# A change to a kernel

A Trainium2 kernel in Tile. Each change is traced through the code before it is run; then its result is given, and at the end why.

## The inputs

From the reference program:

~~~python
D_MODEL = 2048
BATCH = 1
SEQ = 256
DEPTH = 1
CHUNK = 64
N_HEADS_M = 4
HEAD_DIM_M = 256
D_M = N_HEADS_M * HEAD_DIM_M
N_HEADS_SB = 8
HEAD_DIM_SB = 128
D_SB = N_HEADS_SB * HEAD_DIM_SB
CONV_W = 4
D_FF = 5632
D_PLE = 256
Q_BLOCK = 128
ALPHA = (2.0 * DEPTH) ** 0.25
BETA = (8.0 * DEPTH) ** -0.25
LN_EPS = 1e-5
NEG_BIG = -1e30
F_BIAS_LO = 3.0
F_BIAS_HI = 6.0
IN_COLS = 4 * D_M + 2 * N_HEADS_M + 3 * D_SB + 2 * D_MODEL
kernel_name = "hybrid_mlstm_stickbreaking_macaron_deepnorm"
_drawn_inputs = setup_inputs
def setup_inputs(seed: int = 0) -> dict:
    key = jax.random.key(seed)
    ks = jax.random.split(key, 24)
    f32 = jnp.float32
    def nrm(k, shape, scale):
        return jax.random.normal(k, shape, f32) * scale
    col_scale = jnp.concatenate([
        jnp.ones((2 * D_M,), f32), jnp.full((D_M,), BETA, f32),
        jnp.ones((D_M + 2 * N_HEADS_M + 2 * D_SB,), f32), jnp.full((D_SB,), BETA, f32),
        jnp.ones((2 * D_MODEL,), f32)])
    f_bias = jnp.linspace(F_BIAS_LO, F_BIAS_HI, N_HEADS_M, dtype=f32)
    b_gates_m = jnp.concatenate([nrm(ks[5], (DEPTH, N_HEADS_M), 0.1),
                                 f_bias[None, :] + nrm(ks[6], (DEPTH, N_HEADS_M), 0.1)], axis=-1)
    return {
        "x": nrm(ks[0], (BATCH, SEQ, D_MODEL), 1.0),
        "p": nrm(ks[1], (DEPTH, BATCH, SEQ, D_PLE), 1.0),
        "ffn1_w1": nrm(ks[2], (DEPTH, D_MODEL, D_FF), D_MODEL ** -0.5),
        "ffn1_w3": nrm(ks[3], (DEPTH, D_MODEL, D_FF), D_MODEL ** -0.5),
        "ffn1_w2": nrm(ks[4], (DEPTH, D_FF, D_MODEL), BETA * D_FF ** -0.5),
        "ln1_g": 1.0 + nrm(ks[7], (DEPTH, D_MODEL), 0.02),
        "ln1_b": nrm(ks[8], (DEPTH, D_MODEL), 0.02),
        "w_in": nrm(ks[9], (DEPTH, D_MODEL, IN_COLS), D_MODEL ** -0.5) * col_scale,
        "b_gates_m": b_gates_m,
        "conv_m": nrm(ks[10], (DEPTH, CONV_W, 2 * D_M), CONV_W ** -0.5),
        "norm_m": 1.0 + nrm(ks[11], (DEPTH, D_M), 0.02),
        "w_up_m": nrm(ks[12], (DEPTH, D_M, D_MODEL), BETA * D_M ** -0.5),
        "w_up_sb": nrm(ks[13], (DEPTH, D_SB, D_MODEL), BETA * D_SB ** -0.5),
        "w_out": nrm(ks[14], (DEPTH, D_MODEL, D_MODEL), BETA * D_MODEL ** -0.5),
        "ln2_g": 1.0 + nrm(ks[15], (DEPTH, D_MODEL), 0.02),
        "ln2_b": nrm(ks[16], (DEPTH, D_MODEL), 0.02),
        "ffn2_w1": nrm(ks[17], (DEPTH, D_MODEL, D_FF), D_MODEL ** -0.5),
        "ffn2_w3": nrm(ks[18], (DEPTH, D_MODEL, D_FF), D_MODEL ** -0.5),
        "ffn2_w2": nrm(ks[19], (DEPTH, D_FF, D_MODEL), BETA * D_FF ** -0.5),
        "ln3_g": 1.0 + nrm(ks[20], (DEPTH, D_MODEL), 0.02),
        "ln3_b": nrm(ks[21], (DEPTH, D_MODEL), 0.02),
        "w_ple_gate": nrm(ks[22], (DEPTH, D_MODEL, D_MODEL), D_MODEL ** -0.5),
        "w_ple_proj": nrm(ks[23], (DEPTH, D_PLE, D_MODEL), D_PLE ** -0.5),
    }
def setup_inputs(seed=0):
    import zlib
    import numpy as np
    out = dict(_drawn_inputs(seed))
    spreads = {}
    factors = {'ln1_g': 3.088,
     'ln1_b': 2.885,
     'norm_m': 8.0,
     'ln2_g': 3.022,
     'ln2_b': 3.196,
     'ln3_g': 3.201,
     'ln3_b': 3.073}
    for name, (base, spread) in spreads.items():
        noise = np.random.default_rng([zlib.crc32(name.encode()), seed]).standard_normal(out[name].shape)
        drawn = base * np.exp(spread * noise) if base else spread * noise
        out[name] = jnp.asarray(drawn.astype(out[name].dtype))
    for name, factor in factors.items():
        out[name] = (out[name] * factor).astype(out[name].dtype)
    return out
~~~

## The kernel

This version passes the check below. Parts that the changes do not touch are left out, as marked.

~~~python
import heapq
from contextlib import ExitStack
import concourse.bass as bass
import concourse.tile as tile
from concourse import mybir
from concourse._compat import with_exitstack
F32 = mybir.dt.float32
F32R = mybir.dt.float32r
ACT = mybir.ActivationFunctionType
ALU = mybir.AluOpType
P = 128
S = 256
TT = S // P
D = 2048
FF = 5632
HM, DM = 4, 256
HS, DS = 8, 128
PLE = 256
ALPHA = 2.0 ** 0.25
EPS = 1e-5
COL = 512
PAGES = 44
TEMP_BUFS = 6
FORMED = 8
SPARE = 2
RAW_FFN, RAW_MIX, RAW_EDGE, RAW_HELD = 16, 8, 4, 8
SPLIT_FFN, SPLIT_MIX, SPLIT_EDGE, SPLIT_HELD = 5, 4, 11, 8
EDGE = 8
PSUM_BUFS = 6
SKEW = 8
WARM2 = 2
TURN_GAP = 3.4
DELAY = {
# ... lines 34 to 38 left out
    def __init__(self):
        self.now = 0.0
        self.heap = []
        self.count = 0
        self.slots = []
    def spawn(self, gen, delay=0.0):
        self.count += 1
        heapq.heappush(self.heap, (self.now + delay, self.count, gen))
    def spaced(self, gen, delay, gap):
        due = self.now + delay
        for t in sorted(self.slots):
            if abs(t - due) < gap - 1e-9:
                due = t + gap
        self.slots = [t for t in self.slots if t > self.now - gap] + [due]
        self.spawn(gen, due - self.now)
    def step(self):
        due, _, gen = heapq.heappop(self.heap)
        try:
            delay = next(gen)
        except StopIteration:
            return
        self.count += 1
        heapq.heappush(self.heap, (max(due, self.now) + delay, self.count, gen))
    def run(self):
        while self.heap and self.heap[0][0] <= self.now + 1e-9:
            self.step()
    def until(self, ready):
        while not ready():
            assert self.heap, "nothing left to run"
            self.step()
class ActT:
    def __init__(self, alloc, forms=None, delay="form"):
        self.alloc, self.delay = alloc, delay
        self.forms, self.whole = forms, {}
        self.tiles = {}
        self.left = {}
        self.users = {}
    def get(self, c, tt):
        if (c, tt) not in self.tiles:
            self.tiles[c, tt] = self.alloc()
            self.left[c, tt] = 4
        return self.tiles[c, tt]
    def mark(self, c, tt, n):
        self.left[c, tt] -= n
    def planned(self, c, tt):
        self.users[c, tt] = self.users.get((c, tt), 0) + 1
    def used(self, c, tt):
        self.users[c, tt] -= 1
        return self.users[c, tt] == 0
    def ready(self, c, tt):
        return self.left.get((c, tt)) == 0
class Raw:
    def __init__(self, src, cols, plus=None):
        self.src, self.cols, self.plus, self.tile = src, cols, plus, None
class Weight:
    def __init__(self, raw, loads, frees, make=None, after=None):
        self.raw, self.loads, self.frees, self.make, self.after = raw, loads, frees, make, after
        self.cols, self.uses, self.index, self.made = raw.cols, 0, None, False
        self.then = None
class Unit:
    def __init__(self, tile, tt, acc, act, chunk, sub, start, stop, done):
        self.tile, self.cols, self.tt, self.acc = tile, tile.cols, tt, acc
        self.act, self.chunk, self.sub = act, chunk, sub
        self.start, self.stop, self.done = start, stop, done
        self.onto = False
        tile.uses += 1
        act.planned(chunk, tt)
class Boundary:
    def __init__(self, mixer):
        self.mixer = mixer
def weave(main, side):
    n = sum(isinstance(u, Unit) for u in main)
    out, at, seen = [], 0, 0
    for u in main:
        out.append(u)
        if isinstance(u, Unit):
            seen += 1
            while at < len(side) and at * n < seen * len(side):
                if side[at] is not None:
                    out.append(side[at])
                at += 1
    return out
def flat(pairs):
    return [u for p in pairs for u in p]
def skewed(pairs):
    return [p[0] for p in pairs] + [p[1] for p in pairs]
@with_exitstack
def kernel_body(
    ctx: ExitStack,
    tc: tile.TileContext,
    x, p, ffn1_w1, ffn1_w3, ffn1_w2, ln1_g, ln1_b, w_in, b_gates_m, conv_m, norm_m,
    w_up_m, w_up_sb, w_out, ln2_g, ln2_b, ffn2_w1, ffn2_w3, ffn2_w2, ln3_g, ln3_b,
    w_ple_gate, w_ple_proj, out,
):
    nc = tc.nc
    x, out = x[0], out[0]
    p = p[0, 0]
    w_in, w_out, w_up_m, w_up_sb = w_in[0], w_out[0], w_up_m[0], w_up_sb[0]
    consts = ctx.enter_context(tc.tile_pool(name="consts", bufs=1))
    res_pool = ctx.enter_context(tc.tile_pool(name="res", bufs=1))
    page_pool = ctx.enter_context(tc.tile_pool(name="page", bufs=PAGES))
    temp_pool = ctx.enter_context(tc.tile_pool(name="temp", bufs=TEMP_BUFS))
    small = ctx.enter_context(tc.tile_pool(name="small", bufs=4))
    ps_pool = ctx.enter_context(tc.tile_pool(name="ps", bufs=PSUM_BUFS, space=bass.MemoryType.PSUM))
    dram_pool = ctx.enter_context(tc.tile_pool(name="kept", bufs=1, space=bass.MemoryType.DRAM))
    seed_pool = ctx.enter_context(tc.tile_pool(name="seed", bufs=1, space=bass.MemoryType.PSUM))
    ctx.enter_context(tc.manual_schedule())
    seeded = [seed_pool.tile([P, COL], F32, name=f"seeded{k}") for k in range(2)]
    sched = Sched()
    temps = [0]
    def temp():
        sched.until(lambda: temps[0] < TEMP_BUFS)
        temps[0] += 1
        return temp_pool.tile([P, COL], F32, name="temp", tag="temp")
    def drop(n=1):
        temps[0] -= n
    def misc(shape):
        return ps_pool.tile(shape, F32, name="ms", tag="ps")
    def big(shape=(P, 1024)):
        return page_pool.tile(list(shape), F32, name="big", tag="page")
    pages, held = [0], [0]
    def act_tile():
        pages[0] += 1
        return page_pool.tile([P, 2, 4, P], F32R, name="actT", tag="page")
    tables = {ACT.Silu: "silu_and_others", ACT.Sigmoid: "sigmoid_and_others", ACT.Sqrt: "sqrt_and_others",
              ACT.Exp: "natural_log_exp_and_others", ACT.Ln: "natural_log_exp_and_others"}
    table = [None]
    def use_table(func):
        if func in tables and tables[func] != table[0]:
            table[0] = tables[func]
            nc.scalar.preload_act_table_set(table[0])
    def activate(out, in_, func, **kw):
        use_table(func)
        nc.scalar.activation(out, in_, func, **kw)
    ones = consts.tile([P, P], F32, name="ones")
    nc.vector.memset(ones[:], 1.0)
    ident = consts.tile([P, P], F32, name="ident")
    nc.gpsimd.affine_select(ident[:], ones[:], pattern=[[-1, P]], compare_op=ALU.is_equal,
                            fill=0.0, base=0, channel_multiplier=1)
    eps = consts.tile([P, 1], F32, name="eps")
    nc.vector.memset(eps[:], EPS)
    xres = [res_pool.tile([P, D], F32, name=f"xres{t}") for t in range(TT)]
    def load_x(c, t):
        cs = slice(c * COL, (c + 1) * COL)
        nc.sync.dma_start(out=xres[t][:, cs], in_=x[t * P:(t + 1) * P, cs])
    tri = consts.tile([P, P], F32, name="tri")
    nc.gpsimd.affine_select(tri[:], ones[:], pattern=[[-1, P]], compare_op=ALU.is_ge,
                            fill=0.0, base=0, channel_multiplier=1)
    def split_psum(hi, lo, ps):
        nc.scalar.copy(hi, ps)
        nc.vector.tensor_tensor(out=lo, in0=ps, in1=hi, op=ALU.subtract)
    def transposed(src, act, c, t):
        ps = misc([P, 4, P])
        for k in range(4):
            nc.tensor.transpose(ps[:, k], src[:, k * P:(k + 1) * P], ident[:])
        dst = act.get(c, t)
        nc.scalar.copy(dst[:, 0], ps[:])
        if act.forms:
            nc.scalar.copy(whole(act, c, t), ps.rearrange("q k s -> q (k s)"))
        nc.vector.tensor_tensor(out=dst[:, 1], in0=ps[:], in1=dst[:, 0], op=ALU.subtract)
        finished(act, c, t)
    def whole(act, c, t):
        if c not in act.whole:
            act.whole[c] = big()
            pages[0] += 1
        return act.whole[c][:, t * COL:(t + 1) * COL]
    def finished(act, c, t):
        act.mark(c, t, 4)
        if act.forms and all(act.ready(c, h) for h in range(TT)):
            sched.spawn(form_turn(act, c), DELAY[act.delay] + 3.0 * c)
    def form_turn(act, c):
        a = [act.whole[c][:, t * COL:(t + 1) * COL] for t in range(TT)]
        s12, s34 = temp(), temp()
        l, r = slice(0, 2 * P), slice(2 * P, 4 * P)
        nc.vector.tensor_tensor(out=s12[:, l], in0=a[1][:, l], in1=a[1][:, r], op=ALU.subtract)
        nc.vector.tensor_tensor(out=s12[:, r], in0=s12[:, l], in1=a[0][:, l], op=ALU.subtract)
        nc.vector.tensor_tensor(out=s34[:, l], in0=a[0][:, l], in1=a[1][:, l], op=ALU.subtract)
        nc.vector.scalar_tensor_tensor(out=s34[:, r], in0=a[0][:, r], scalar=-1.0, in1=s12[:, r],
                                       op0=ALU.mult, op1=ALU.subtract)
        yield 4.0
        pages[0] -= 1
        for h, src in enumerate((s12, s34)):
            dst = act.forms.get(c, h)
            split_psum(dst[:, 0], dst[:, 1], src.rearrange("q (k s) -> q k s", s=P))
            drop()
            act.forms.mark(c, h, 4)
    def rows_of(w, r, col0, cols):
        return Raw(w[r:r + 2 * P, col0:col0 + cols].rearrange("(k p) c -> p k c", p=P), cols)
    def plain(raw):
        return Weight(raw, [raw], [raw])
    def group(w, rows, col0, cols, act, done):
        accs = [{} for _ in range(TT)]
        pairs = []
        for i, r in enumerate(rows):
            tile = plain(rows_of(w, r, col0, cols))
            pairs.append([Unit(tile, t, accs[t], act, r // COL, r % COL // P,
                               i == 0, i == len(rows) - 1, done) for t in range(TT)])
        return pairs
    def seven(wa, wb, rows, col0, cols, act, done, grown=False):
        n = rows // (4 * P)
        banks = {k: {} for k in "XEBW"}
        def unit(m, i, tile, src, half, sub, bank, first):
            u = Unit(tile, half, banks[bank], src, i, sub, first and i == 0, i == n - 1,
                     lambda ps, t, m=m: done(m, banks))
            u.onto = not first
            return u
        def quarter(w, i, sub):
            return rows_of(w, (4 * i + sub) * P, col0, cols)
        def grow(raw, src):
            def load():
                nc.gpsimd.dma_start(out=raw.tile[:, :, :cols], in_=src.src, accum_op=ALU.add)
            return load
        def plus(a, b):
            def make():
                nc.vector.tensor_tensor(out=a.tile[:, :, :cols], in0=a.tile[:, :, :cols], in1=b.tile[:, :, :cols],
                                        op=ALU.add)
            return make
        one, five, six, two, four, seventh, third = [], [], [], [], [], [], []
        for i in range(n):
            t, b21 = quarter(wa, i, 0), quarter(wa, i, 2)
            w1, w5, w6 = Weight(t, [t], []), Weight(t, [], []), Weight(t, [], [])
            w1.then = grow(t, quarter(wb, i, 0))
            w5.then = grow(t, quarter(wb, i, 2))
            one.append(unit(1, i, w1, act, 0, 0, "X", True))
            five.append(unit(5, i, w5, act.forms, 0, 0, "E", True))
            six.append(unit(6, i, w6, act.forms, 0, 2, "B", False))
            b12, b22 = quarter(wb, i, 0), quarter(wb, i, 2)
            if grown:
                w6.then = grow(t, quarter(wa, i, 2))
                w2, w4 = Weight(b21, [b21], [b21]), Weight(t, [], [t])
                w3, w7 = Weight(b22, [b22], []), Weight(b22, [], [b22])
                w3.then = grow(b22, b12)
            else:
                w2, w4 = Weight(b21, [b21], []), Weight(t, [], [t, b21], plus(t, b21))
                w7, w3 = Weight(b12, [b12, b22], [b12], plus(b12, b22)), Weight(b22, [], [b22])
            two.append(unit(2, i, w2, act, 0, 2, "X", False))
            four.append(unit(4, i, w4, act, 1, 2, "E", False))
            seventh.append(unit(7, i, w7, act.forms, 1, 0, "W", False))
            third.append(unit(3, i, w3, act.forms, 1, 2, "B", False))
        if grown:
            rest = third[:1] + flat(zip(third[1:], seventh[:-1])) + seventh[-1:]
        else:
            rest = flat(zip(seventh, third))
        return one, five, six, two, four, rest
    def chained(parts):
        out = list(parts[0][0]) + [None] * FORMED
        for j, (_, five, six, two, four, rest) in enumerate(parts):
            ahead = list(parts[j + 1][0]) if j + 1 < len(parts) else []
            n = len(five)
            out += five + [None] * 3 + six + two[:1]
            for i in range(n):
                out += two[i + 1:i + 2] + four[i:i + 1] + (ahead[i - 2:i - 1] if i >= 2 else [])
            ahead = ahead[n - 2:]
            for i, u in enumerate(rest):
                out += [u] + ahead[i:i + 1]
        return out
    program = []
    def boundary(mixer):
        program.append(Boundary(mixer))
    class Norm:
        def __init__(self, g, b, act, alpha, delay, step, then=None):
            self.g_in, self.b_in, self.act, self.then = g, b, act, then
            self.alpha, self.delay, self.step = alpha, delay, step
            self.stats, self.left = {}, 8
        def load(self):
            use_table(ACT.Sqrt)
            self.g, self.b = [big(), big()], [big(), big()]
            pages[0] += 4
            for k in range(2):
                ks = slice(k * 1024, (k + 1) * 1024)
                nc.sync.dma_start(out=self.g[k][:], in_=self.g_in[ks].partition_broadcast(P))
                nc.sync.dma_start(out=self.b[k][:], in_=self.b_in[ks].partition_broadcast(P))
            raw = temp()
            n = D // P
            nc.sync.dma_start(out=raw[0:n, 0:P], in_=self.g_in.rearrange("(c q) -> c q", q=P))
            nc.sync.dma_start(out=raw[n:2 * n, 0:P], in_=self.b_in.rearrange("(c q) -> c q", q=P))
            sched.spawn(self.columns(raw, n), DELAY["gb"])
        def columns(self, raw, n):
            ps = misc([P, 2 * n])
            nc.tensor.transpose(ps[:], raw[0:2 * n, 0:P], ident[0:2 * n, 0:2 * n])
            self.gb = small.tile([P, 2, n], F32, name="gb", tag="gb", bufs=1)
            nc.vector.tensor_copy(out=self.gb[:], in_=ps.rearrange("q (a c) -> q a c", c=n))
            drop()
            return
            yield
        def chunk(self, t, c):
            if t not in self.stats:
                self.stats[t] = small.tile([P, 4, 6], F32, name="stats", tag="stats")
            nc.vector.bn_stats(out=self.stats[t][:, c], in_=xres[t][:, c * COL:(c + 1) * COL])
            if c == 3:
                sched.spawn(self.finish(t))
        def finish(self, t):
            mv = small.tile([P, 2], F32, name="mv", tag="mv")
            nc.vector.bn_aggr(out=mv[:], in_=self.stats[t][:])
            rstd = small.tile([P, 1], F32, name="rstd", tag="rstd")
            activate(rstd[:], mv[:, 1:2], ACT.Sqrt, bias=eps[:, 0:1])
            nc.vector.reciprocal(out=rstd[:], in_=rstd[:])
            held[0] = 1 + t
            for c in range(4):
                xs = xres[t][:, c * COL:(c + 1) * COL]
                nc.vector.tensor_scalar(out=xs, in0=xs, scalar1=mv[:, 0:1], scalar2=rstd[:, 0:1],
                                        op0=ALU.subtract, op1=ALU.mult)
                sched.spawn(self.turn(t, c), DELAY["ln_turn"] + DELAY["ln_step"] * c)
            return
            yield
        def turn(self, t, c):
            act = self.act
            ps = misc([P, 4, P])
            for k in range(4):
                nc.tensor.transpose(ps[:, k], xres[t][:, (4 * c + k) * P:(4 * c + k + 1) * P], ident[:])
            y = whole(act, c, t) if act.forms else temp()[:]
            for k in range(4):
                g, b = (self.gb[:, i, 4 * c + k:4 * c + k + 1] for i in range(2))
                activate(y[:, k * P:(k + 1) * P], ps[:, k], ACT.Identity, scale=g, bias=b)
            dst, y = act.get(c, t), y.rearrange("q (k s) -> q k s", s=P)
            nc.scalar.copy(dst[:, 0], y)
            yield DELAY["ln_low"]
            nc.vector.tensor_tensor(out=dst[:, 1], in0=y, in1=dst[:, 0], op=ALU.subtract)
            if not act.forms:
                drop()
            finished(act, c, t)
            self.left -= 1
            if self.left == 4 and held[0] == 1:
                held[0] = 2
            if self.left == 0:
                held[0] = 0
                sched.spawn(self.rows(), self.delay)
        def rows(self):
            for c in range(4):
                for t in range(TT):
                    xs = xres[t][:, c * COL:(c + 1) * COL]
                    gs = slice((c % 2) * COL, (c % 2 + 1) * COL)
                    g, b = self.g[c // 2][:, gs], self.b[c // 2][:, gs]
                    if self.alpha is None:
                        nc.vector.tensor_tensor(out=xs, in0=xs, in1=g, op=ALU.mult)
                        nc.vector.tensor_tensor(out=xs, in0=xs, in1=b, op=ALU.add)
                    else:
                        nc.vector.scalar_tensor_tensor(out=xs, in0=xs, scalar=self.alpha, in1=g,
                                                       op0=ALU.mult, op1=ALU.mult)
                        nc.vector.scalar_tensor_tensor(out=xs, in0=b, scalar=self.alpha, in1=xs,
                                                       op0=ALU.mult, op1=ALU.add)
                    yield self.step
            pages[0] -= 4
            if self.then:
                self.then()
    def scaled(xs):
        nc.gpsimd.tensor_scalar(out=xs, in0=xs, scalar1=ALPHA, scalar2=None, op0=ALU.mult)
    def ffn(w1, w3, w2, act, norm, skew=True, ahead=()):
        n = FF // COL
        hT = ActT(act_tile)
        def turn(src, c, t):
            transposed(src, hT, c, t)
            drop()
            return
            yield
        def up(c):
            s = {}
            def gate(ps, t):
                s[t] = temp()
                activate(s[t][:], ps, ACT.Silu)
            def hidden(ps, t):
                nc.vector.tensor_tensor(out=s[t][:], in0=ps, in1=s[t][:], op=ALU.mult)
                sched.spaced(turn(s[t], c, t), DELAY["h"] + 2.0 * t, TURN_GAP)
            return group(w1, range(0, D, 2 * P), c * COL, COL, act, gate), group(w3, range(0, D, 2 * P), c * COL, COL, act, hidden)
        def up7(c):
            s = {}
            def both(out, a, b, op):
                nc.vector.tensor_tensor(out=out, in0=a, in1=b, op=op)
# ... lines 407 to 430 left out
            def silu(out, src):
                activate(out[:], src, ACT.Silu)
                return
                yield
            def late(w):
                nc.vector.scalar_tensor_tensor(out=s[1][:], in0=w, scalar=-1.0, in1=s[1][:],
                                               op0=ALU.mult, op1=ALU.mult)
                sched.spaced(turn(s[1], c, 1), DELAY["h"], TURN_GAP)
                return
                yield
            return seven(w1, w3, D, c * COL, COL, act, done)
        def down(*chunks):
            pairs = []
            for g in range(D // COL):
                def add(ps, t, g=g):
                    xs = xres[t][:, g * COL:(g + 1) * COL]
                    nc.vector.scalar_tensor_tensor(out=xs, in0=ps, scalar=0.5, in1=xs,
                                                   op0=ALU.mult, op1=ALU.add)
                    if n - 1 in chunks:
                        norm.chunk(t, g)
                pairs += group(w2, [c * COL + r for c in chunks for r in (0, 2 * P)], g * COL, COL, hT, add)
            return pairs
        gate, hidden = zip(*(up(c) for c in (0, 5, 8)))
        program.extend((skewed(gate[0][:SKEW]) if skew else flat(gate[0][:SKEW])) + flat(gate[0][SKEW:]))
        rest, tail = down(9), down(10)
        main = flat(hidden[0] + gate[1] + down(0) + hidden[1] + down(1) + down(2) + down(5) + down(3) + gate[2] + down(4)
                    + hidden[2] + down(6) + down(7, 8))
        program.extend(main[:8] + weave(main[8:], chained([up7(c) for c in (1, 2, 3, 4, 6, 7, 9, 10)])))
        program.append(norm.load)
        program.extend(ahead)
        program.extend(flat(rest) + flat(tail[:-SKEW]) + skewed(tail[-SKEW:]))
        boundary(True)
    xT = ActT(act_tile, ActT(act_tile))
    def start(c, t):
        xs = xres[t][:, c * COL:(c + 1) * COL]
        transposed(xs, xT, c, t)
        scaled(xs)
        return
        yield
    x1T = ActT(act_tile, ActT(act_tile), "form1")
    norm1 = Norm(ln1_g[0], ln1_b[0], x1T, None, 30.0, 6.0, lambda: sched.spawn(spill(), 6.0))
    ffn(ffn1_w1[0], ffn1_w3[0], ffn1_w2[0], xT, norm1, skew=False, ahead=[lambda: mixer_setup()])
    st = {}
    flags = set()
    kept = [dram_pool.tile([P, D], F32, name=f"kept{t}") for t in range(TT)]
    def spill():
        for t in range(TT):
            nc.gpsimd.dma_start(out=kept[t][:], in_=xres[t][:])
        flags.add("spilt")
        return
        yield
    def refill():
        for c in range(4):
            for t in range(TT):
                cs = slice(c * COL, (c + 1) * COL)
                nc.sync.dma_start(out=xres[t][:, cs], in_=kept[t][:, cs])
        flags.add("refilled")
        return
        yield
    def mixer_setup():
# ... lines 491 to 496 left out
        st["cw"] = small.tile([P, 64], F32, name="cw", bufs=1)
        st["bi"] = small.tile([HM, 1], F32, name="bi", bufs=1)
        st["bf"] = small.tile([HM, 1], F32, name="bf", bufs=1)
# ... lines 500 to 502 left out
        def later():
            yield 12.0
            ps = misc([P, 64])
            nc.tensor.transpose(ps[:], raw[0:64, 0:P], ident[0:64, 0:64])
            nc.vector.tensor_copy(out=st["cw"][:], in_=ps[:])
            drop()
            flags.add("cw")
        sched.spawn(later())
    def wait(*names):
        while not all(f in flags for f in names):
            yield 0.6
    sq0 = 2 * DM * HM + 2 * DM * HM + 2 * HM
    def sb_columns(ps, t, first, count):
        for which in range(3):
            lo, hi = max(first, 8 * which), min(first + count, 8 * which + 8)
            if lo >= hi:
                continue
            name = ("sq", "sk", "sv")[which]
            src = ps[:, (lo - first) * DS:(hi - first) * DS]
            if which == 2:
                if (name, t) not in st:
                    st[name, t] = big()
                cs = slice((lo - 16) * DS, (hi - 16) * DS)
                nc.scalar.copy(st[name, t][:, cs], src)
                flags.update((name, t, h - 16) for h in range(lo, hi))
            else:
                stage = temp()
                nc.scalar.copy(stage[:, :(hi - lo) * DS], src)
                sched.spawn(sb_turn(name, t, stage, lo - 8 * which, hi - lo), DELAY["sbt"])
    def sb_turn(name, t, stage, h0, n):
        ps = misc([P, 4, P])
# ... lines 534 to 548 left out
    def gates_done(ps, t):
        stage_g[t] = small.tile([P, 2 * HM], F32, name="gst", tag="gst", bufs=2)
        nc.scalar.copy(stage_g[t][:], ps[:, 0:2 * HM])
        sb_columns(ps[:, 2 * HM:], t, 0, 2)
        if t == TT - 1:
            sched.spawn(gates(), DELAY["g0"])
    def gates():
        ps = misc([HM, 2, S])
# ... lines 557 to 577 left out
        ps = misc([P, 2, TT, HM])
# ... lines 579 to 581 left out
        st["a"] = small.tile([P, TT, HM], F32, name="aT", bufs=1)
        st["em"] = small.tile([P, TT, HM], F32, name="em", bufs=1)
        nc.vector.tensor_copy(out=st["a"][:], in_=ps[:, 0])
        activate(st["em"][:], ps[:, 1], ACT.Exp, scale=-1.0)
        flags.add("gates")
    def qk_done(which, g):
        stage = {}
        def done(ps, t):
            stage[t] = temp()
            nc.scalar.copy(stage[t][:], ps)
            if t == TT - 1:
                sched.spawn(conv(which, g, stage), DELAY["cv0"])
        return done
    def conv(which, g, stage):
        yield from wait("cw")
        for e in range(2):
# ... lines 598 to 603 left out
            if ("qk", h) not in st:
                st["qk", h] = page_pool.tile([P, 2, 2, S], F32, name="qk", tag="page")
            acc = temp().rearrange("q (k s) -> q k s", s=S)
            for k in range(2):
                b = 8 * which + 2 * h + k
                w = lambda j: st["cw"][:, j * 16 + b:j * 16 + b + 1]
                activate(acc[:, k], ps[:, k], ACT.Copy, scale=w(3))
                for j in range(3):
# ... lines 612 to 620 left out
    def v_done(g):
        def done(ps, t):
            st["v", t, g] = big()[:, 0:2 * (DM + 1)].rearrange("q (h d) -> q h d", d=DM + 1)
            nc.vector.memset(st["v", t, g][:, :, DM:], 1.0)
            nc.scalar.copy(st["v", t, g][:, :, 0:DM], ps.rearrange("q (h d) -> q h d", d=DM))
            flags.add(("v", t, g))
        return done
    def load_norm_m():
        st["nm"] = big()
        nc.sync.dma_start(out=st["nm"][:], in_=norm_m[0].partition_broadcast(P))
    def mo_done(g):
        def done(ps, t):
            if ("mo", t) not in st:
                st["mo", t] = big()
            cs = slice(g * COL, (g + 1) * COL)
            activate(st["mo", t][:, cs], ps, ACT.Sigmoid)
            nc.gpsimd.tensor_tensor(out=st["mo", t][:, cs], in0=st["mo", t][:, cs],
                                    in1=st["nm"][:, cs], op=ALU.mult)
            flags.add(("mo", t, g))
        return done
    ymT, ysbT = ActT(act_tile), ActT(act_tile)
    def diag(tl):
        return tl[:, 0:512].rearrange("q (a s) -> q a s", s=S)[:, :, 0:P]
    def mlstm(h):
        yield from wait("gates", ("qk", 0, h), ("qk", 1, h), ("v", 0, h // 2), ("v", 1, h // 2))
        d = temp()
        ps = misc([P, S])
        nc.tensor.matmul(ps[:], st["sel"][:, h], st["M"], start=True, stop=True)
        for s in range(2):
            activate(d[:, 256 * s:256 + P * s], ps[:, P * s:], ACT.Exp, scale=-1.0,
                                 bias=st["a"][:, s, h:h + 1])
        nc.gpsimd.affine_select(diag(d), diag(d), pattern=[[0, 2], [1, P]], compare_op=ALU.is_ge,
                                fill=0.0, base=0, channel_multiplier=-1)
        yield DELAY["m0"]
        q, k = st["qk", h][:, 0], st["qk", h][:, 1]
        ps = misc([P, 3 * P])
        for s in range(2):
            for b in range(2):
                nc.tensor.matmul(ps[:, 256 * s:256 + P * s], k[:, b, s * P:(s + 1) * P], q[:, b, s * P:],
                                 start=(b == 0), stop=(b == 1))
        nc.vector.scalar_tensor_tensor(out=d[:, 0:3 * P], in0=ps[:], scalar=DM ** -0.5, in1=d[:, 0:3 * P],
                                       op0=ALU.mult, op1=ALU.mult)
        yield DELAY["m1"]
        mv = small.tile([P, TT, 2], F32, name="hmv", tag="hmv")
        r = small.tile([P, TT], F32, name="hr", tag="hr")
        hs = temp().rearrange("q (t e) -> q t e", t=TT)
        for t in range(TT):
            ps = misc([P, DM + 1])
            for s in range(t + 1):
                off = s * 256 + (t - s) * P
                nc.tensor.matmul(ps[:], d[:, off:off + P], st["v", s, h // 2][:, h % 2], start=(s == 0), stop=(s == t))
            nc.vector.tensor_scalar(out=r[:, t:t + 1], in0=ps[:, DM:], scalar1=-1.0, scalar2=st["em"][:, t, h:h + 1],
                                    op0=ALU.mult, op1=ALU.max)
            nc.vector.tensor_tensor(out=r[:, t:t + 1], in0=ps[:, DM:], in1=r[:, t:t + 1], op=ALU.max)
            nc.vector.reciprocal(out=r[:, t:t + 1], in_=r[:, t:t + 1])
            activate(hs[:, t], ps[:, 0:DM], ACT.Copy, scale=r[:, t:t + 1])
            yield DELAY["m2"]
        drop()
        for t in range(TT):
            stats = small.tile([P, 6], F32, name="hst", tag="hst")
            nc.vector.bn_stats(out=stats[:], in_=hs[:, t])
            nc.vector.bn_aggr(out=mv[:, t], in_=stats[:])
        rstd = small.tile([P, TT, 1], F32, name="hrs", tag="hrs")
        activate(rstd[:], mv[:, :, 1:2], ACT.Sqrt, bias=eps[:, 0:1])
        yield DELAY["m3"]
        yield from wait(("mo", 0, h // 2), ("mo", 1, h // 2))
        nc.vector.reciprocal(out=rstd[:], in_=rstd[:])
        for t in range(TT):
            nc.vector.tensor_scalar(out=hs[:, t], in0=hs[:, t], scalar1=mv[:, t, 0:1], scalar2=rstd[:, t],
                                    op0=ALU.subtract, op1=ALU.mult)
            nc.vector.tensor_tensor(out=hs[:, t], in0=hs[:, t], in1=st["mo", t][:, h * DM:(h + 1) * DM], op=ALU.mult)
        yield DELAY["m4"]
        for t in range(TT):
            ps = misc([P, 2, P])
            for b in range(2):
                nc.tensor.transpose(ps[:, b], hs[:, t, b * P:(b + 1) * P], ident[:])
            dst = ymT.get(h // 2, t)
            bs = slice(2 * (h % 2), 2 * (h % 2) + 2)
            split_psum(dst[:, 0, bs], dst[:, 1, bs], ps[:])
            ymT.mark(h // 2, t, 2)
        drop()
    def stick(h):
        yield from wait(*[(n, t, h) for n in ("sq", "sk", "sv") for t in range(TT)])
        q, k = st["sq", "T", h // 4][:, h % 4], st["sk", "T", h // 4][:, h % 4]
        ps = misc([P, 3 * P])
        for s in range(2):
            nc.tensor.matmul(ps[:, 256 * s:256 + P * s], k[:, s * P:(s + 1) * P], q[:, s * P:], start=True, stop=True)
        z, sp = temp(), temp()
        n = slice(0, 3 * P)
        activate(z[:, n], ps[:], ACT.Copy, scale=DS ** -0.5)
        activate(sp[:, n], ps[:], ACT.Abs, scale=DS ** -0.5)
        activate(sp[:, n], sp[:, n], ACT.Exp, scale=-1.0)
        activate(sp[:, n], sp[:, n], ACT.Ln, bias=ones[:, 0:1])
        yield DELAY["s0"]
        nc.vector.scalar_tensor_tensor(out=sp[:, n], in0=z[:, n], scalar=0.0, in1=sp[:, n], op0=ALU.max, op1=ALU.add)
        nc.gpsimd.affine_select(diag(sp), diag(sp), pattern=[[0, 2], [1, P]], compare_op=ALU.is_gt,
                                fill=0.0, base=0, channel_multiplier=-1)
        yield DELAY["s1"]
        ps = misc([P, 3 * P])
        nc.tensor.matmul(ps[:], tri[:], sp[:, n], start=True, stop=False)
        nc.tensor.matmul(ps[:, P:2 * P], ones[:], sp[:, 2 * P:3 * P], start=False, stop=True)
        nc.vector.tensor_tensor(out=z[:, n], in0=z[:, n], in1=ps[:], op=ALU.subtract)
        activate(z[:, n], z[:, n], ACT.Exp)
        nc.gpsimd.affine_select(diag(z), diag(z), pattern=[[0, 2], [1, P]], compare_op=ALU.is_gt,
                                fill=0.0, base=0, channel_multiplier=-1)
        drop()
        yield DELAY["s2"]
        ps = misc([P, S])
        for s in range(2):
            nc.tensor.matmul(ps[:, P * s:], st["sv", s][:, h * DS:(h + 1) * DS], z[:, 256 * s:256 + P * s],
                             start=(s == 0), stop=(s == 1))
        for t in range(TT):
            dst = ysbT.get(h // 4, t)
            split_psum(dst[:, 0, h % 4], dst[:, 1, h % 4], ps[:, t * P:(t + 1) * P])
            ysbT.mark(h // 4, t, 1)
        drop()
    def in_sequence(gens):
        for g in gens:
            yield from g
    def columns(col0, cols, done):
        return flat(group(w_in, range(0, D, 2 * P), col0, cols, x1T, done))
    head = group(w_in, range(0, D, 2 * P), 0, COL, x1T, qk_done(0, 0))
    program.extend(skewed(head[:SKEW]) + flat(head[SKEW:]))
    program.extend(columns(4096, 2 * HM + 2 * DS, gates_done))
    main = columns(1024, COL, qk_done(1, 0))
    for g in range(2):
        if g:
            main += columns(COL, COL, qk_done(0, 1)) + columns(1024 + COL, COL, qk_done(1, 1))
        else:
            main.append(load_norm_m)
        main += columns(2048 + g * COL, COL, v_done(g))
        main.append(lambda g=g: sched.spawn(in_sequence([mlstm(2 * g), mlstm(2 * g + 1)])))
        main += columns(3072 + g * COL, COL, mo_done(g))
    for first, n in ((2, 4), (8, 4), (16, 4), (6, 2), (12, 4), (20, 4)):
        main += columns(sq0 + first * DS, n * DS, lambda ps, t, f=first, n=n: sb_columns(ps, t, f, n))
        if first == 16:
            main.append(lambda: [sched.spawn(in_sequence([stick(a), stick(a + 2), stick(a + 4), stick(a + 6)]))
                                 for a in (0, 1)])
    mergedT = ActT(act_tile)
    ga0 = sq0 + 3 * HS * DS
    gt = {}
    def gates7(g):
        def place(t, half):
            if (g, t) not in gt:
                assert g > 1 or "spilt" in flags
                gt[g, t] = xres[t][:, g * 1024:(g + 1) * 1024] if g < 2 else big()[:]
            return gt[g, t][:, half * COL:(half + 1) * COL]
        def done(m, banks):
            ps = {k: v["ps"][:] for k, v in banks.items() if v}
            if m == 5:
                e = temp()
                nc.scalar.copy(e[:], ps["E"])
                banks["B"]["ps"], banks["W"]["ps"] = seeded
                nc.vector.tensor_tensor(out=banks["B"]["ps"][:], in0=ps["X"], in1=e[:], op=ALU.subtract)
                drop()
            elif m == 6:
                nc.scalar.copy(banks["W"]["ps"][:], ps["B"])
            elif m == 4:
                nc.scalar.copy(place(1, 0), ps["E"])
            elif m == 2:
                sched.spawn(gate(0, 0, ps["X"], 1.0), DELAY["silu"])
            elif m == 7:
                c = place(1, 0)
                nc.vector.tensor_tensor(out=c, in0=ps["W"], in1=c, op=ALU.add)
                sched.spawn(gate(1, 0, c, 1.0), DELAY["silu"])
            elif m == 3:
                sched.spawn(gate(0, 1, ps["B"], -1.0))
                sched.spawn(gate(1, 1, ps["W"], -1.0))
        def gate(t, half, src, sign):
            activate(place(t, half), src, ACT.Sigmoid, scale=sign)
            flags.add(("gate", g, half, t))
            return
            yield
        return seven(w_in[:, ga0:ga0 + D], w_in[:, ga0 + D:ga0 + 2 * D], D, g * COL, COL, x1T, done)
    def up_done(g, half):
        def done(ps, t):
            sched.until(lambda: ("gate", g, half, t) in flags)
            a = gt[g, t][:, half * COL:(half + 1) * COL]
            nc.vector.tensor_tensor(out=a, in0=ps, in1=a, op=ALU.mult)
            if half:
                m = gt[g, t][:, 0:COL]
                nc.vector.tensor_tensor(out=m, in0=m, in1=a, op=ALU.add)
                if g == 3:
                    sched.spawn(merge_turn(g, t), DELAY["mt"])
        return done
    def merge_turn(g, t):
        transposed(gt[g, t], mergedT, g, t)
        return
        yield
    def ups(g, half):
        if half:
            return flat(group(w_up_sb, range(0, HS * DS, 2 * P), g * COL, COL, ysbT, up_done(g, 1)))
        return flat(group(w_up_m, range(0, HM * DM, 2 * P), g * COL, COL, ymT, up_done(g, 0)))
    for half in range(2):
        for g in range(3):
            main += ups(g, half)
    program.extend(weave(main, chained([gates7(g) for g in range(4)])))
    program.append(lambda: [sched.spawn(merge_turn(g, t), 1.0 + 2.0 * g + t) for g in range(3) for t in range(TT)])
    program.append(lambda: sched.spawn(refill(), 14.0))
    program.extend(ups(3, 0) + ups(3, 1))
    x2T = ActT(act_tile, ActT(act_tile))
    norm2 = Norm(ln2_g[0], ln2_b[0], x2T, ALPHA, 24.0, 5.0)
    def out_done(g):
        def done(ps, t):
            xs = xres[t][:, g * COL:(g + 1) * COL]
            assert "refilled" in flags
            nc.vector.scalar_tensor_tensor(out=xs, in0=xs, scalar=ALPHA, in1=ps, op0=ALU.mult, op1=ALU.add)
            norm2.chunk(t, g)
        return done
    for g in range(4):
        pairs = group(w_out, range(0, D, 2 * P), g * COL, COL, mergedT, out_done(g))
        if g == 3:
            program.extend(flat(pairs[:-SKEW]) + skewed(pairs[-SKEW:]))
        else:
            program.extend(flat(pairs))
        if g == 1:
            program.append(norm2.load)
    boundary(False)
    x3T = ActT(act_tile)
    norm3 = Norm(ln3_g[0], ln3_b[0], x3T, None, 6.0, 2.6)
    ffn(ffn2_w1[0], ffn2_w3[0], ffn2_w2[0], x2T, norm3)
    pT = ActT(act_tile)
    proj = {}
    def load_p():
        for t in range(TT):
            raw = temp()
            nc.sync.dma_start(out=raw[:, 0:PLE], in_=p[t * P:(t + 1) * P])
            sched.spawn(turn_p(raw, t), 8.0)
    def turn_p(raw, t):
        ps = misc([P, 2, P])
        for k in range(2):
            nc.tensor.transpose(ps[:, k], raw[:, k * P:(k + 1) * P], ident[:])
        dst = pT.get(0, t)
        split_psum(dst[:, 0, 0:2], dst[:, 1, 0:2], ps[:])
        pT.mark(0, t, 4)
        drop()
        return
        yield
    def proj_done(g):
        def done(ps, t):
            if (g // 2, t) not in proj:
                proj[g // 2, t] = big()
            nc.scalar.copy(proj[g // 2, t][:, (g % 2) * COL:(g % 2 + 1) * COL], ps)
        return done
    def ple_done(c0, n):
        def done(ps, t):
            cs = slice(c0, c0 + n)
            y = temp()[:, :n]
            activate(y, ps, ACT.Sigmoid)
            nc.vector.tensor_tensor(out=y, in0=y, in1=proj[c0 // 1024, t][:, c0 % 1024:c0 % 1024 + n], op=ALU.mult)
            nc.vector.tensor_tensor(out=y, in0=y, in1=xres[t][:, cs], op=ALU.add)
            nc.sync.dma_start(out=out[t * P:(t + 1) * P, cs], in_=y)
            drop()
        return done
    at = len(program) - 24
    program.insert(at, load_p)
    for g in range(4):
        program.extend(flat(group(w_ple_proj[0], range(0, PLE, 2 * P), g * COL, COL, pT, proj_done(g))))
    for c0, n in ((0, COL), (512, COL), (1024, COL), (1536, 256), (1792, 256)):
        pairs = group(w_ple_gate[0], range(0, D, 2 * P), c0, n, x3T, ple_done(c0, n))
        program.extend(flat(pairs) if c0 else skewed(pairs[:SKEW]) + flat(pairs[SKEW:]))
    def warm(n):
        ps = misc([P, P])
        for _ in range(n):
            nc.tensor.matmul(ps[:], ones[:], ones[:], start=True, stop=True)
    for ps in seeded:
        for k in range(4):
            nc.tensor.matmul(ps[:, k * P:(k + 1) * P], ones[:], ones[:], start=k == 0, stop=k == 3)
    weights, edges = [], []
    for u in program:
        if isinstance(u, Boundary):
            edges.append((len(weights), u.mixer))
        elif isinstance(u, Unit) and u.tile.index is None:
            u.tile.index = len(weights)
            weights.append(u.tile)
    raws = [r for w in weights for r in w.loads]
    splits = {}
    pos = {"load": 0, "split": 0, "at": 0, "raw": 0}
    def mixing():
        j = pos["split"]
        return held[0] or any(-EDGE <= j - e < EDGE for e, _ in edges) or [m for e, m in edges if e <= j][-1:] == [True]
    def limits(j):
        if held[0]:
            return RAW_HELD, SPLIT_HELD if held[0] == 2 else 0
        if any(-EDGE <= j - e < EDGE for e, _ in edges):
            return RAW_EDGE, SPLIT_EDGE
        mixer = [m for e, m in edges if e <= j][-1:] == [True]
        return (RAW_MIX, SPLIT_MIX) if mixer else (RAW_FFN, SPLIT_FFN)
    def pieces(j):
        return [slice(0, 1), slice(1, 2)] if j == 0 else [slice(0, 2)]
    def loads(most=len(raws)):
        while (pos["load"] < most and pos["raw"] < (4 if pos["at"] < 6 else limits(pos["split"])[0])
               and (mixing() or pages[0] + pos["raw"] + 2 * max(limits(pos["split"])[1], len(splits)) < PAGES - SPARE)):
            j = pos["load"]
            r = raws[j]
            r.tile = page_pool.tile([P, 2, COL], F32, name="raw", tag="page")
            for ks in pieces(j):
                nc.sync.dma_start(out=r.tile[:, ks, :r.cols], in_=r.src[:, ks])
                if j == 0 and ks.start == 0:
                    load_x(0, 1)
            if r.plus is not None:
                nc.gpsimd.dma_start(out=r.tile[:, :, :r.cols], in_=r.plus, accum_op=ALU.add)
            pos["load"] += 1
            pos["raw"] += 1
    def make(j):
        if j >= len(weights):
            return
        w = weights[j]
        if w.after is not None and w.after.index >= pos["split"]:
            return
        if w.make and not w.made and all(r.tile is not None for r in w.loads):
            w.make()
            w.made = True
    def split_one():
        j = pos["split"]
        w = weights[j]
        make(j)
        assert w.made or not w.make
        r = w.raw.tile[:, :, :w.cols]
        splits[j] = [page_pool.tile([P, 2, COL], F32R, name="split", tag="page") for _ in range(2)]
        hi, lo = (h[:, :, :w.cols] for h in splits[j])
        for ks in pieces(j):
            nc.scalar.copy(hi[:, ks], r[:, ks])
            make(j + 1)
            if weights[min(j + 1, len(weights) - 1)].made or not weights[min(j + 1, len(weights) - 1)].make:
                make(j + 2)
            nc.vector.tensor_tensor(out=lo[:, ks], in0=r[:, ks], in1=hi[:, ks], op=ALU.subtract)
        if w.then:
            w.then()
        pos["split"] += 1
        pos["raw"] -= len(w.frees)
        for r in w.frees:
            r.tile = None
        loads()
    def splits_due():
        most = pos["at"] + 3 if pos["at"] < 8 else len(weights)
        while pos["split"] < most and len(splits) < limits(pos["split"])[1]:
            split_one()
    for c in range(4):
        if c == 0:
            load_x(0, 0)
            loads(1)
        for t in range(TT):
            if c:
                load_x(c, t)
            sched.spawn(start(c, t), max(0.01 * t, 5.2 * c + 1.3 * t - 2.6))
        loads(2 * c + 2)
    sched.run()
    split_one()
    sched.now = 0.02
    sched.run()
    splits_due()
    warm(WARM2)
    for u in program:
        if isinstance(u, Boundary):
            continue
        if not isinstance(u, Unit):
            u()
            continue
        sched.until(lambda: u.act.ready(u.chunk, u.tt))
        j = u.tile.index
        pos["at"] = max(pos["at"], j)
        while pos["split"] <= j:
            split_one()
        if u.start:
            u.acc["ps"] = ps_pool.tile([P, COL], F32, name="mm", tag="ps")
        ps = u.acc["ps"][:, :u.cols]
        a, w = u.act.tiles[u.chunk, u.tt], splits[j]
        for k in range(2):
            hi, lo = a[:, 0, u.sub + k], a[:, 1, u.sub + k]
            first, last = u.start and k == 0, u.stop and k == 1
            nc.tensor.matmul(ps, hi, w[0][:, k, :u.cols], start=first, stop=False, skip_group_check=u.onto)
            nc.tensor.matmul(ps, hi, w[1][:, k, :u.cols], start=False, stop=False, skip_group_check=u.onto)
            nc.tensor.matmul(ps, lo, w[0][:, k, :u.cols], start=False, stop=last, skip_group_check=u.onto)
# ... lines 995 to 998 left out
        if u.act.used(u.chunk, u.tt):
            pages[0] -= 1
        if u.stop:
            u.done(ps, u.tt)
# ... lines 1003 to 1005 left out
_INS = ["x", "p", "ffn1_w1", "ffn1_w3", "ffn1_w2", "ln1_g", "ln1_b", "w_in", "b_gates_m", "conv_m", "norm_m",
        "w_up_m", "w_up_sb", "w_out", "ln2_g", "ln2_b", "ffn2_w1", "ffn2_w3", "ffn2_w2", "ln3_g", "ln3_b",
        "w_ple_gate", "w_ple_proj"]
_OUTS = [((1, S, D), "float32")]
def kernel(**inputs):
# ... lines 1011 to 1015 left out
    for name in _INS:
        a = np.ascontiguousarray(inputs[name])
        arrays[f"in_{name}_dram"] = a
        args.append(nc.dram_tensor(f"in_{name}_dram", a.shape, mybir.dt.from_np(a.dtype), kind="ExternalInput").ap())
    for i, (shape, dtype) in enumerate(_OUTS):
        dt = mybir.dt.from_np(np.dtype(dtype))
        args.append(nc.dram_tensor(f"out_{i}_dram", shape, dt, kind="ExternalOutput").ap())
# ... lines 1023 to 1027 left out
~~~

## The check

Each version is built for the chip and then run in the instruction-level simulator with its race detector on. The run must end, and the outputs must be finite and agree with the reference within bounds. A version can fail by a data race, a semaphore race, a deadlock, NaN or inf, wrong values, a read of memory that it has not written, or a refusal by the build. The simulator fills memory that was never written with NaN and refuses most reads of bytes that still belong to an earlier tile. Tile gives a tile its slot at its first write; tiles of one tag take their slots in the order in which the code first writes them, while other ready work may be reordered; a deadlock over slots is found when the kernel is built.

## Change 1, to the kernel above

~~~diff
--- before.py
+++ after.py
@@ -156,7 +156,7 @@
         return ps_pool.tile(shape, F32, name="ms", tag="ps")
     def big(shape=(P, 1024)):
         return page_pool.tile(list(shape), F32, name="big", tag="page")
-    pages, held = [0], [0]
+    pages, held, room = [0], [0], [RAW_MIX, SPLIT_MIX]
     def act_tile():
         pages[0] += 1
         return page_pool.tile([P, 2, 4, P], F32R, name="actT", tag="page")
@@ -293,6 +293,8 @@
                 out += [u] + ahead[i:i + 1]
         return out
     program = []
+    def rooms(*n):
+        return lambda: room.__setitem__(slice(0, len(n)), n)
     def boundary(mixer):
         program.append(Boundary(mixer))
     class Norm:
@@ -742,18 +744,20 @@
     head = group(w_in, range(0, D, 2 * P), 0, COL, x1T, qk_done(0, 0))
     program.extend(skewed(head[:SKEW]) + flat(head[SKEW:]))
     program.extend(columns(4096, 2 * HM + 2 * DS, gates_done))
-    main = columns(1024, COL, qk_done(1, 0))
+    main = [rooms(10)] + columns(1024, COL, qk_done(1, 0)) + [rooms(9)]
     for g in range(2):
         if g:
-            main += columns(COL, COL, qk_done(0, 1)) + columns(1024 + COL, COL, qk_done(1, 1))
+            main += [rooms(10)] + columns(COL, COL, qk_done(0, 1)) + [rooms(8)] + columns(1024 + COL, COL, qk_done(1, 1))
         else:
             main.append(load_norm_m)
         main += columns(2048 + g * COL, COL, v_done(g))
         main.append(lambda g=g: sched.spawn(in_sequence([mlstm(2 * g), mlstm(2 * g + 1)])))
         main += columns(3072 + g * COL, COL, mo_done(g))
+    main.append(rooms(11))
     for first, n in ((2, 4), (8, 4), (16, 4), (6, 2), (12, 4), (20, 4)):
         main += columns(sq0 + first * DS, n * DS, lambda ps, t, f=first, n=n: sb_columns(ps, t, f, n))
         if first == 16:
+            main.append(rooms(9))
             main.append(lambda: [sched.spawn(in_sequence([stick(a), stick(a + 2), stick(a + 4), stick(a + 6)]))
                                  for a in (0, 1)])
     mergedT = ActT(act_tile)
@@ -811,10 +815,12 @@
         if half:
             return flat(group(w_up_sb, range(0, HS * DS, 2 * P), g * COL, COL, ysbT, up_done(g, 1)))
         return flat(group(w_up_m, range(0, HM * DM, 2 * P), g * COL, COL, ymT, up_done(g, 0)))
+    main.append(rooms(8))
     for half in range(2):
         for g in range(3):
             main += ups(g, half)
     program.extend(weave(main, chained([gates7(g) for g in range(4)])))
+    program.append(rooms(10, 6))
     program.append(lambda: [sched.spawn(merge_turn(g, t), 1.0 + 2.0 * g + t) for g in range(3) for t in range(TT)])
     program.append(lambda: sched.spawn(refill(), 14.0))
     program.extend(ups(3, 0) + ups(3, 1))
@@ -905,7 +911,7 @@
         if any(-EDGE <= j - e < EDGE for e, _ in edges):
             return RAW_EDGE, SPLIT_EDGE
         mixer = [m for e, m in edges if e <= j][-1:] == [True]
-        return (RAW_MIX, SPLIT_MIX) if mixer else (RAW_FFN, SPLIT_FFN)
+        return room if mixer else (RAW_FFN, SPLIT_FFN)
     def pieces(j):
         return [slice(0, 1), slice(1, 2)] if j == 0 else [slice(0, 2)]
     def loads(most=len(raws)):
~~~

### Trace

1. Hunks in order.
- Hunk 1: adds the Python list `room = [RAW_MIX, SPLIT_MIX]` = [8, 4]. No tile.
- Hunk 2: `rooms(*n)` returns a callable that overwrites `room[0:len(n)]`.
- Hunk 3: puts `rooms(10)`, `rooms(9)`, `rooms(10)`, `rooms(8)`, `rooms(11)`, `rooms(9)` into `main`.
- Hunk 4: `rooms(8)` before the `ups`; `rooms(10, 6)` after the woven block.
- Hunk 5: `limits` returns `room` in the mixer. This touches the number of live `raw` and `split` tiles under tag "page" (44 slots).

2. No engine instruction, operand, shape or semaphore is added. Only the emission point of `page_pool.tile(... name="raw")`, its `nc.sync.dma_start`, and `split_one` moves. PAGES stays 44, each page 4096 bytes per partition, so pool space is unchanged.

3. Do the callables disturb the program? `weave` counts `n = sum(isinstance(u, Unit) for u in main)` and advances `seen` only on Units, so the interleave with the `chained` side list is as before. The main loop runs `if not isinstance(u, Unit): u()`. Slice assignment of the tuple (10,) to `slice(0, 1)` leaves [10, 4]; `rooms(10, 6)` gives [10, 6]. `limits(...)[0]` and `[1]` index a list as well as a tuple. `at = len(program) - 24` counts from the end of ffn2, after all insertions. `edges` counts weights only. Closed.

4. Does earlier loading read wrong data? `seven` chains on one raw tile `t`: `w1.then = grow(t, ...)`, `w5.then`, and `plus(t, b21)`. These are emitted inside `split_one` in weight order, and `make` requires `all(r.tile is not None for r in w.loads)`. `make(j + 1)` and `make(j + 2)` are called per split index; `w4` has empty loads, so its timing depends on j only. `w7` has loads [b12, b22]; more raws ahead only makes them present sooner, and `plus(b12, b22)` writes b12, which no other weight reads. Deeper splitting (6) is active only over plain `group` weights. Values are untouched.

5. The remaining question is slots. In `loads` the guard is `mixing() or pages[0] + ... < PAGES - SPARE`, so in the mixer the page count is not tested at all; `pos["raw"] < limits(...)[0]` is the only cap. Mixer `big()` tiles are not counted in `pages`. Does any new level push live pages beyond 44 where the holders' readers sit behind the blocked write? `tc.manual_schedule()` is on and same-tag tiles are first written in code order, so an overrun at one program point can be a cycle. The live set is therefore counted at each point.

6. Fixed cost. x1T: 4 chunks × 2 = 8 pages, live until the last `columns` unit. x1T.forms: 8 pages, live until `seventh`/`third` of gates7(3). Splits: 4 × 2 = 8. Sum 24, leaving 20 for raws plus mixer tiles. The `whole` tiles are released after `form_turn`.

7. Pace of the weave. Main units: qk 4 × 16 = 64, v 32, mo 32, sb 96, ups 6 × 8 = 48, total 272. Side: n = 2048/512 = 4, seven lists × 4 = 28 units per part, 112 units, plus 8 + 4 × 3 = 20 Nones, 132 entries. Part 0 occupies entries 0–42, part 1 43–73, part 2 74–104, part 3 105–131. Main unit s corresponds to entry 0.485·s.

8. Calibration on the old level, raw 8, at the second mlstm pair (main 96–128). Live: qk four heads until mlstm 0/1 finish (up to 4), v four (two dying), mo 2, nm 1, sq 1, ymT up to 4, norm1 g and b 4 until `rows` ends (early, since `"spilt"` must precede gates7(0) m == 4). A realistic peak is qk 2–4, v 2–4, mo 2, nm 1, sq 1, ymT 2: 10 to 14. With 24 + 8 that gives 42 to 46. The top value 46 exceeds 44, so qk 4 and v 4 likely do not both hold in passing code: mlstm 0/1 have likely released part by then. This region keeps raw 8 up to `rooms(11)`.

9. New levels.
- `rooms(10)`, main 0–16: mixer tiles are qk 2, sq staging pages (lines of `sb_turn` left out; the printed use `st["sq", "T", h // 4]` suggests one per four heads), norm1 g, b 4, and `whole` up to 4 while forms are being made. 24 + 10 + 2 + 1 + 4 = 41 with `whole` gone; during forming, forms grow as `whole` shrinks (2 gained, 1 lost per chunk), so the sum stays at or below about 42.
- `rooms(9)`, main 16–48: qk 2, sq 1, nm 1, v 2, mo 2, g/b up to 4, ymT up to 2: 24 + 9 + 14 = 47 at worst, 43 once g and b are released. The old level would give 46 at worst, which the passing code makes unlikely, so g and b likely leave before mo and ymT arrive.
- `rooms(10)`, main 48–64: qk 2 + 2 new, sq 1, nm 1, v 2, mo 2, ymT 0–2. mlstm(0) starts at main 32 but waits for `("mo", 1, 0)` at main 48, and mlstm(1) runs after it. So qk[1], v, mo stay; qk[0] is dead after stage m0. Count: 24 + 10 + qk 3 + 1 + 1 + 2 + 2 + ymT 2 = 45 if qk[2], qk[3] are created before raws drain; `conv` starts only after main 64 plus a delay, when `rooms(8)` has run. Before that: 24 + 10 + 1 + 1 + 1 + 2 + 2 + 2 = 43.

10. Drain after `rooms(8)`: raws fall only as splits free them, two frees needed, about four main units. `DELAY["cv0"]` is left out. If conv comes first, qk[2], qk[3] add 2, giving 45 unless mlstm(1) has passed m0 or m1 (qk[1], v released), which sixteen units allow. This is tight and not settled by printed lines.

11. `rooms(11)`, main 128–176. nm dies at 128. Live: ymT 2 then 4, mo 2, v 2 and qk up to 2 while mlstm 2/3 finish, sq 1–2, sk 1, sv 2 from main 160+. At 128: 24 + 11 + ymT 2 + mo 2 + v 2 + qk 1 + sq 1 = 43, ymT 4 arriving as qk dies: 44; first = 2 covers sq heads 2–5 and may add a second sq page: 45, depending on when mlstm(3) ends. The raw count also climbs only at `loads()` inside `split_one`. At 176: ymT 4, sq 2, sk 1, sv 2 = 9, total 44. Borderline again.

12. `rooms(9)`, main 176–224: ymT 4, sq 2, sk 2, sv 2, ysbT 2, and gt[2, t] `big()` 2 (m == 4 of part 2 near entry 95, main 196): 14 + 24 + 9 = 47 nominal. The old level gives 46, above 44 in passing code. Resolution: x1T pages retire per chunk only in the last block, and a momentary overrun resolves when the oldest holder's readers are already emitted. The count is thus an upper bound, and the passing code has little slack here; one extra page is the sharpest new risk.

13. `rooms(10, 6)`: x1T and forms are dead. ymT 4, ysbT 4, gt 4, mergedT 8, raws 10, splits 12 = 42, with norm2's 4 arriving after ymT and ysbT die. `limits` switches to edge values within EDGE. Fits.

14. Weighing. No data, race or operand fault arises; the only failure mode is a slot deadlock at build. Steps 10 to 12 reach or nominally pass 44, with no guard line, since `mixing()` bypasses the test. The counts overstate the passing code by about two, which puts most new levels within 44. The riskiest access is the raw load under `rooms(9)` near main 196, capped only by `pos["raw"] < limits(...)[0]`. Forecast: a narrow pass, deadlock the alternative.

Verdict before the run: it passes the check (chance of passing: 55 in 100).

### Result

The version deadlocked.

~~~text
DeadlockException: Deadlock detected!
Tile ms_8325 (needed by I-8326, InstMatmult from kernel.py::650) is waiting for a slot of tag 'ps' of pool 'ps' (bufs=6); all of that tag's slots are held by mm_7348, mm_7818, mm_8266, mm_8291, ms_8312, ms_8318.
Tile raw_8304 (needed by I-8305, InstDMACopy from kernel.py::924) is waiting for a slot of tag 'page' of pool 'page' (bufs=44); all of that tag's slots are held by actT_5847, actT_5867, actT_5886, actT_5907, actT_6002, actT_6019, actT_6036, actT_6054, actT_6346, actT_6349, actT_6432, actT_6435, actT_6473, actT_6476, actT_6523, actT_6526, actT_7171, actT_7177, big_5535, big_6386, big_6409, big_7091, big_7113, big_7964, big_7973, qk_7521, raw_7338, raw_8182, raw_8223, raw_8225, raw_8246, raw_8283, raw_8285, raw_8287, raw_8289, raw_8302, split_8242, split_8243, split_8261, split_8262, split_8279, [cut]
If the tiles on a line above must be live at the same time, raise bufs= for their tag or give some of them another tag.
  line 1029, in kernel: with tile.TileContext(nc) as tc:
~~~

## Trying a fix

Page waiter raw_8304 queues behind 44 holders: 18 actT, 7 big, 1 qk, 10 raws, hence 8 splits, the last 3 being cut. `rooms(11)` admits that eleventh raw: 34 + 11 = 45. It runs after main unit 112 (three qk groups are in `main`, so not 128), before mlstm(2) ends. The ids after raw_8304 fit mlstm(2)'s two transposes: ms_8312 and ms_8318 hold 'ps' until new `ymT` pages, queued behind raw_8304, take their splits. ms_8325 is then mlstm(3)'s first matmul, so TensorE stops. With those two pages only 44 - 34 - 2 = 8 raws fit. A repair must delay the raise until mlstm(3) has likely freed its pages. Likewise `rooms(9)` must end before the second `sk` page meets `gt[2]`: 36 + 9 = 45.

~~~diff
--- before.py
+++ after.py
@@ -754,7 +754,8 @@
         main.append(lambda g=g: sched.spawn(in_sequence([mlstm(2 * g), mlstm(2 * g + 1)])))
         main += columns(3072 + g * COL, COL, mo_done(g))
-    main.append(rooms(11))
     for first, n in ((2, 4), (8, 4), (16, 4), (6, 2), (12, 4), (20, 4)):
         main += columns(sq0 + first * DS, n * DS, lambda ps, t, f=first, n=n: sb_columns(ps, t, f, n))
+        if first in (8, 6):
+            main.append(rooms(10 if first == 8 else 8))
         if first == 16:
             main.append(rooms(9))
~~~

Level 8 now lasts through the mlstm(2) to mlstm(3) handover, where 34 + 8 + 2 = 44. From unit 144 ten raws join 28 fixed and `ymT` pages, two `sq`, one `sk` and two `sv`: 43. Nine raws with two `ysbT` pages make 44 until unit 176, then eight return. The levels before the handover already got past the scheduler. Left-out `sb_turn` pages and delays, the stick timing and the untested `rooms(10, 6)` remain the risks; a pass is more likely than not. Chance of passing: 66 in 100.

The patched version passed the check.

The pass confirms that keeping eight raws through the handover cures the overrun; the patched version was not run on a chip. It gives up the raise between units 112 and 144, one page of `rooms(11)` from there to unit 160, and the ninth raw from unit 176 to 208. The early return to eight was not tested alone, and its "36 + 9 = 45" counts `sk` pages from left-out `sb_turn` lines, so it is a guess; it is also two below step 12's 14 + 24 = 38, and no line says which pages it drops. `loads` still skips its page test while `mixing()` holds, and a guard there would also have to count pages that `pages` leaves out, such as those of `v_done` and `mo_done`.

## Why change 1 failed

The rule comes from the check's description: tiles of one tag take their slots at first write, in code order. A prefetched page that finds the tag full must therefore not stand ahead of pages without which the holders' last readers cannot run. Before the change `RAW_MIX` = 8 protected these lines, because `loads` tests no page count in the mixer. The patch restores that margin by tuning, not by a guard.

On a chip. The build stops while the instructions are being ordered, so no program exists and nothing reaches a chip.

The trace in hindsight. Step 11 visited the right place and closed it wrongly: "ymT 4 arriving as qk dies: 44". The order was assumed. `in_sequence([mlstm(2 * g), mlstm(2 * g + 1)])` starts `mlstm(3)` only after `mlstm(2)` has written both new `ymT` pages, and `mlstm(2)` waits for the `"mo"` flags, set just before `rooms(11)` runs. So the qk page of head 3 is still live. The message's 34 pages other than raws are also two more than the 32 that the step counted at unit 128, likely from lines left out, so 34 + 11 = 45 overran even before the new `ymT` pages.

Step 14 then discounted every sum: "The counts overstate the passing code by about two". That figure matches the 46 that steps 9 and 12 gave for the old level; at step 11's point the count was two short.

Step 12 called `rooms(9)` the sharpest risk. The patched version keeps 9 there for 16 main units and then returns to 8; no run shown tests 9 beyond that with the handover mended. Its m == 4 falls at entry 93, near unit 181, not unit 196.

Step 7 counted four qk blocks in `main`, but `head` goes into `program` before it: `main` has three, so 48 qk units and 256 in all. The unit numbers of steps 11, 12 and 14 are off accordingly. Steps 6 and 12 also ended the x1T pages with the last `columns` block (unit 208), but `two` and `four` of `gates7(3)` read them until entry 123, near unit 239. No step linked "page" to "ps".

To carry over. When a change raises a prefetch depth on a shared pool tag at a point where no test counts all of that tag's tiles, count the live tiles there in code order, keeping each tile until its last reader is emitted. A sum above `bufs` should not be discounted by a margin guessed from another point of the program.
